# A change to a kernel

A Trainium2 kernel in raw Bass. Each change is traced through the code before it is run; then its result is given, and at the end why.

## The inputs

From the reference program:

~~~python
D_MODEL = 1024
BATCH = 1
SEQ = 512
DEPTH = 2
GRID_W = 64
CTX_LEN = 256
D_FF = 4 * D_MODEL
N_MOD = 6
MLA_HEADS = 8
QK_NOPE = 64
QK_ROPE = 32
QK_DIM = QK_NOPE + QK_ROPE
V_DIM = 64
MLA_WIDTH = MLA_HEADS * V_DIM
Q_LORA = 256
KV_LORA = 128
AXIS_DIM = QK_ROPE // 2
ROPE_THETA = 10000.0
Q_BLOCK = 128
SM_SCALE = 1.0 / math.sqrt(QK_DIM)
CONF_WIDTH = 256
CONF_K = 31
SC_WIDTH = 256
SC_K = 3
MIX_WIDTH = MLA_WIDTH + CONF_WIDTH + SC_WIDTH
Q_END = Q_LORA
KV_START = Q_END
KV_END = KV_START + KV_LORA
ROPE_END = KV_END + QK_ROPE
CONF_END = ROPE_END + 2 * CONF_WIDTH
IN_WIDTH = CONF_END + 3 * SC_WIDTH
EPS = 1e-6
DEPTH_2 = 1
HEAD_DIM = 64
ROPE_DIMS = HEAD_DIM // 4
ROPE_THETA_2 = 500000.0
NORM_EPS = 1e-6
NEG_INF = -1e30
NSA_HEADS = 8
NSA_KV_GROUPS = 2
NSA_Q_PER_KV = NSA_HEADS // NSA_KV_GROUPS
CMP_BLOCK = 32
CMP_STRIDE = 16
CMP_HIDDEN = 256
SLC_BLOCK = 64
SLC_TOPN = 16
FORCE_SCORE = 1e3
WIN = 512
NSA_QBLOCK = 64
DIL_PATTERNS = ((128, 1), (512, 4), (2048, 16))
def setup_inputs(seed=0):
    out = dict(first_inputs(seed))
    for name, value in second_inputs(seed + 1).items():
        if name != "x":
            out[name + "_2"] = value
    return out
def setup_inputs(seed=0):
    import zlib
    import numpy as np
    out = dict(_drawn_inputs(seed))
    spreads = {}
    factors = {'g_q': 4.124,
     'conf_dw_b': 3.534,
     'conf_ln_b': 4.733,
     'norm1_g_2': 4.546,
     'nsa_q_norm_2': 8.0,
     'nsa_k_norm_2': 8.0,
     'cmp_pe_k_2': 6.522,
     'dil_q_norm_2': 8.0,
     'dil_k_norm_2': 8.0,
     'cmp_pe_v_2': 6.922,
     'norm2_g_2': 8.0}
    for name, (base, spread) in spreads.items():
        noise = np.random.default_rng([zlib.crc32(name.encode()), seed]).standard_normal(out[name].shape)
        drawn = base * np.exp(spread * noise) if base else spread * noise
        out[name] = __import__('jax').numpy.asarray(drawn.astype(out[name].dtype))
    for name, factor in factors.items():
        out[name] = (out[name] * factor).astype(out[name].dtype)
    return out
~~~

## The kernel

This version passes the check below. Parts that the changes do not touch are left out, as marked.

~~~python
from contextlib import ExitStack
import numpy as np
import concourse.bass as bass
from concourse import mybir
ALU = mybir.AluOpType
ACT = mybir.ActivationFunctionType
AX = mybir.AxisListType
F32 = mybir.dt.float32
FR = mybir.dt.float32r
U32 = mybir.dt.uint32
EPS = 1e-6
NEG = -1e30
LAT = (0, 512)
MOMENTS = (0, 192, 512)
# ... lines 15 to 20 stand in the diff
C_N1, C_N2, C_QN, C_KN, C_DQ, C_DK = 0, 8, 16, 17, 20, 23
UW = 16 + 512 + 16 + 256 + 16
Z_KINDS = ["kv", "kr", "q0", "q1", "g0", "a0", "g1", "a1", "h0", "c0", "h1", "c1", "b0", "b1"]
Z2_KINDS = ["kvc0", "kvc1", "q0", "q1", "q2", "q3", "ks", "kw"]
NAT = [slice(128 * i, 128 * i + 128) for i in range(4)]
STRIDED = [slice(a, 512, 4) for a in range(4)]
PART_OF = {event: part for part, events in {
    "att_products": ("k_mm", "q_mm", "v_mm", "rot", "scores", "turned", "values", "pair", "turned_sums", "center"),
    "sparse_products": ("hid_mm", "hidt_mm", "kz_mm", "vcm_mm", "gate_mm", "bones", "rot2", "bs_mm", "bt_mm", "ns_mm", "nt_mm", "no_mm"),
# ... lines 30 to 36 stand in the diff
    "sparse_evicted": ("bs_exp", "ptc", "ns_exp", "ns_turned", "yn"),
    "dilated_evicted": ("mg", "ds_exp", "ds_turned", "yd"),
    "route_evicted": ("qp", "keys", "g_exp", "chosen", "g"),
    "mix_evicted": ("z_act", "m_hi", "y", "relu", "act_hi", "down0"),
    "peer_evicted": ("gelu", "w_hi", "pd0"),
# ... lines 42 to 48 stand in the diff
    "head_rows": ("rope_scaled", "rope_sin", "rope_cos", "rope_add", "blocks"),
    "sparse_rows": ("bs_masked", "bs_max", "bs_less", "bs_sum", "bs_recip", "bs_gate", "bs_gated", "bs_ready",
# ... lines 51 to 57 left out
class Signal:
    def __init__(self, sem, step):
        self.sem, self.step, self.value, self.at = sem, step, 0, {}
# ... lines 61 to 63 left out
class Engine:
    def __init__(self, k, e):
        self.k, self.e, self.seen, self.recent, self.split_to = k, e, {}, None, -1
    def wait_ge(self, name, key):
        if self.k.counting:
            return
        part = PART_OF.get(name, name)
        s = self.k.signals[part]
        value = s.at[name, key]
        if self.seen.get(part, 0) < value:
            self.seen[part] = value
            self.e.wait_ge(s.sem, value)
    def done(self, name, key, step=1):
        part = PART_OF.get(name, name)
        s = self.k.signals.get(part)
        if s is None:
            s = self.k.signals[part] = Signal(self.k.nc.alloc_semaphore(f"s_{part}"), step)
        s.value += step
        assert self.k.counting or s.at[name, key] == s.value, (name, key)
        s.at[name, key] = s.value
        if step == 1:
            self.recent = (name, key)
        return s.sem, step
# ... lines 87 to 94 left out
class Ring:
    def __init__(self, bufs):
        self.bufs, self.at = bufs, {}
        self.begin()
    def begin(self):
        self.free, self.held = [(i, ()) for i in range(len(self.bufs))], {}
    def take(self, eng, key, *ends):
        i, before = self.free.pop(0)
        for end in before:
            eng.wait_ge(*end)
        self.at[key] = self.bufs[i]
        if ends:
            self.free.append((i, ends))
        else:
            self.held[key] = i
        return self.bufs[i]
    def give(self, key, *ends):
        self.free.append((self.held.pop(key), ends))
    def of(self, key):
        return self.at.get(key, self.bufs[0])
class Linear:
    def __init__(self, name, nslab, K, ncol, segs, hh, hl, ready, ends, side=1, order=None):
        self.name, self.nslab, self.K, self.ncol, self.hh, self.hl = name, nslab, K, ncol, hh, hl
        self.segs = segs if callable(segs) else lambda c: segs
        self.ready, self.ends, self.side, self.order = ready, ends, side, order or list(range(K))
# ... lines 120 to 132 left out
class Room:
    def __init__(self, nc, at):
        self.nc, self.at = nc, at
    def tensor(self, name, shape, dt=F32):
# ... lines 137 to 139 left out
        t = self.nc.alloc_sbuf_tensor_at(name, shape, dt, offset=self.at)
        self.at += (size + 31) // 32 * 32
        return t
def memory(k, nc, io):
    base = Room(nc, (nc.sbuf_base + 63) // 64 * 64)
    new = base.tensor
# ... lines 146 to 151 stand in the diff
    k.WKV = nc.alloc_sbuf_tensor_at("WKV", [128, 1024], F32, offset=base.at)
    k.td = [new(f"TD{i}", [128, 768]) for i in range(2)]
    k.rs = [new(f"RS{i}", [128, 768]) for i in range(2)]
    k.epsc = new("epsc", [128, 1])
    k.ident = new("ident", [128, 128])
    k.ones = new("ones", [128, 128])
# ... lines 158 to 162 left out
    k.cols = [new(f"cols{i}", [128, 165]) for i in range(2)]
    k.MODs = [new(f"MODs{i}", [128, 48, 2]) for i in range(2)]
    k.mrow = [new(f"mrow{i}", [128, 256]) for i in range(2)]
    k.csil = new("csil", [128, 48])
    k.AB = new("AB", [128, 6, 8, 2])
# ... lines 168 to 176 left out
    k.U = new("U", [128, 2, UW])
    k.CH = new("CH", [128, 2, UW])
    k.g2 = [new(f"G2{i}", [128, 768]) for i in range(2)]
    k.AHm = nc.alloc_sbuf_tensor_at("AHm", [128, 4, 768], FR, offset=r.at)
    k.ALm = nc.alloc_sbuf_tensor_at("ALm", [128, 4, 768], FR, offset=r.at + 12288)
# ... lines 182 to 189 stand in the diff
    k.V = new("V", [128, 6, 512])
    k.qr = [new(f"QR{i}", [96, 768]) for i in range(2)]
# ... lines 192 to 280 left out
def plan_slabs(k, io):
    plan = []
    mods = [[("mod", l, s) for s in range(25)] for l in range(2)]
    k.mods = {}
    def put(name, i, src):
        plan.append((name, i, True, src))
    def mod(m):
        if m[2] < 24:
            plan.append((m[0:2], m[2], False, io["w_mod"][m[1], m[2]]))
    def woven(name, n, src, rest, each):
        for i in range(n):
            put(name, i, src(i))
            now = [rest.pop(0) for _ in range(min(each(i), len(rest)))]
# ... lines 294 to 301 stand in the diff
        woven(("w_o", l), 4, lambda s: io["w_o"][l, s], rest, lambda s: 1)
        rest = mods[1] if l == 0 else []
        for g in range(8):
            woven(("up", l, g), 2, lambda s: io["w1"][l, 2 * g + s], rest, lambda s: min(g, 1))
            woven(("down", l, g), 2, lambda s: io["w2"][l, 2 * g + s], rest, lambda s: min(g, 1))
    def plain(name, n, src):
# ... lines 308 to 331 left out
    k.slab_of = {(name, i): n for n, (name, i, _, _) in enumerate(plan)}
    k.split_at = [n for n, p in enumerate(plan) if p[2]]
    k.ordinal = {n: i for i, n in enumerate(k.split_at)}
    k.slab_end = {}
def both(l):
    return [LAT, CTX] if l == 0 else [LAT]
def which(s0):
    return 0 if s0 < 512 else 1
def landed_slab(n):
# ... lines 341 to 371 stand in the diff
    if n >= len(k.plan) or not k.plan[n][2] or n <= act.split_to or n in quarters_of(k):
        return
# ... lines 374 to 381 stand in the diff
        return
# ... lines 383 to 399 stand in the diff
        p = k.psum.take(pe, ("mod", l, s))
        w = place_of(k, n)[:, :].rearrange("p (k n) -> p k n", k=8)
        pe.wait_ge("csil", 0)
        pe.wait_ge(*landed_slab(n))
        for kk in range(8):
            q = 32 * (kk % 4)
            mm = pe.e.matmul(p[q:q + 32, 0:256], k.csil[:, 2 * kk:2 * kk + 32], w[:, kk, :], start=(kk < 4), stop=(kk >= 4),
                             tile_position=(0, q))
        mm.then_inc(*pe.done("mod_mm", (l, s)))
    for q in mod_closes(l, s):
        tensor_mod_close(k, pe, l, q)
def tensor_mod_close(k, pe, l, s):
# ... lines 412 to 418 stand in the diff
    if s == 24:
        return
# ... lines 421 to 432 stand in the diff
        vector_mod_close(k, dve, l, q)
def vector_mod_close(k, dve, l, s):
    p, o = k.psum.of(("mod", l, s)), B_MOD + 2 * s
    dve.wait_ge("mod_col", (l, s))
    m = k.MODs[l][:, 2 * s:2 * s + 2, :]
    dve.e.tensor_reduce(m, p[:, 512:768].rearrange("p (c g r) -> p c r g", c=2, g=4)[:, :, 0:2, :], AX.X,
                        ALU.add).then_inc(*dve.done("mod_sum", (l, s)))
    dve.wait_ge("mod_sum", (l, s))
    dve.e.tensor_tensor(
        m, m, k.cols[l][:, o:o + 2].rearrange("p (c v) -> p c v", v=1).broadcast_to([128, 2, 2]),
        ALU.add).then_inc(*dve.done("mod_set", (l, s)))
def vector_scales(k, dve, l, dst, m, g, plus):
    dve.wait_ge("mod_set", (l, 4 * m + 3))
    for v in range(2):
        dve.e.scalar_tensor_tensor(k.AB[:, dst, :, v], k.MODs[l][:, 8 * m:8 * m + 8, v], plus, k.cols[l][:, g:g + 8],
                                   ALU.add, ALU.mult).then_inc(*dve.done("scale", (l, dst, v)))
def vector_scale_squares(k, dve, l, d):
# ... lines 450 to 456 stand in the diff
        out = {}
# ... lines 458 to 464 stand in the diff
                n = k.slab_of[L.name, c // L.per]
                wh, wl = split_views(k, n, L.K)
                if c not in out:
                    out[c] = ring.take(pe, (L.name, c), *L.ends(c))
                if n not in quarters_of(k):
                    pe.wait_ge("slab_lo", n)
                k.slab_end[n] = (L.name, c)
                cs = slice(128 * (c % L.per), 128 * (c % L.per) + 128)
                for kk in part:
                    first, last = kk == L.order[0], kk == L.order[-1]
                    if n in quarters_of(k):
                        q = 4 * kk // L.K
                        pe.wait_ge("slab_lo", (n, q) if q < 3 else n)
                    pe.wait_ge(*L.ready(kk))
                    for (s0, sn) in L.segs(c):
                        o, z = out[c][:, s0:s0 + sn], slice(s0, s0 + sn)
                        pe.e.matmul(o, wh[:, kk, cs], L.hh[:, kk, z], start=first, stop=False)
                        pe.e.matmul(o, wh[:, kk, cs], L.hl[:, kk, z], start=False, stop=False)
                        mm = pe.e.matmul(o, wl[:, kk, cs], L.hh[:, kk, z], start=False, stop=last)
                if kk == L.order[-1]:
                    mm.then_inc(*pe.done("chunk", (L.name, c)))
        for c in g:
            yield c
        while mods:
            tensor_mod(k, pe, *mods.pop(0)[1:])
def scalar_linear(k, act, L):
    for begun, g in L.groups():
        mods = [m for s in begun for m in k.mods[L.name, s]] + (mods if not begun else [])
        for s in begun:
            scalar_split(k, act, k.slab_of[L.name, s])
# ... lines 495 to 502 left out
def vector_linear(k, dve, L):
    for begun, g in L.groups():
        mods = [m for s in begun for m in k.mods[L.name, s]] + (mods if not begun else [])
# ... lines 506 to 515 left out
def scalar_square(k, act, name, c, src, a, b, squares=None):
    t = (squares or k.TA).take(act, (name, c), ("stat", (name, c)))
    act.e.activation(t[:, a:b], src[:, a:b], ACT.Square).then_inc(*act.done("square", (name, c)))
def scalar_square_summed(k, act, name, c, src, a, b):
    t = k.TA.take(act, (name, c), ("sq_sum", (name, c + 1)) if c < 6 else ("stat", (name, c)))
    act.e.activation(t[:, a:b], src[:, a:b], ACT.Square).then_inc(*act.done("square", (name, c)))
def vector_square_sum(k, dve, name, c, a, b):
    t, before = k.TA.of((name, c)), k.TA.of((name, c - 1))
    dve.wait_ge("square", (name, c))
    if c > 1:
        dve.wait_ge("sq_sum", (name, c - 1))
    dve.e.tensor_tensor(t[:, a:b], t[:, a:b], before[:, a:b], ALU.add).then_inc(*dve.done("sq_sum", (name, c)))
def tensor_stat_sum(k, pe, name, segs, ring=None):
    ring = ring or k.psum
    p = ring.take(pe, ("stat", name), ("rstd_ln", name))
    for c in (6, 7):
        t = k.TA.of((name, c))
        pe.wait_ge(*(("sq_sum", (name, 6)) if c == 6 else ("square", (name, 7))))
        for (s0, sn) in segs:
            mm = pe.e.matmul(p[:, s0:s0 + sn], k.ones[:, :], t[:, s0:s0 + sn], start=(c == 6), stop=(c == 7))
        mm.then_inc(*pe.done("stat", (name, c)))
def tensor_stat(k, pe, name, c, n, segs, ring=None, squares=None, keep=False):
    ring, squares = ring or k.psum, squares or k.TA
    if c == 0:
        ring.take(pe, ("stat", name))
    p, t = ring.of(("stat", name)), squares.of((name, c))
    pe.wait_ge("square", (name, c))
    for (s0, sn) in segs:
        mm = pe.e.matmul(p[:, s0:s0 + sn], k.ones[:, :], t[:, s0:s0 + sn], start=(c == 0), stop=(c == n - 1))
    mm.then_inc(*pe.done("stat", (name, c)))
    if c == n - 1 and not keep:
        ring.give(("stat", name), ("rstd_ln", name))
def scalar_rstd(k, act, name, n, D, segs, ring, *ends):
    scalar_rstd_log(k, act, name, n, D, segs, ring, *ends)
    scalar_rstd_root(k, act, name, segs)
def scalar_rstd_log(k, act, name, n, D, segs, ring, *ends):
    a, b = span(segs)
    p = ring.of(("stat", name))
    r = k.RS.take(act, name, *ends)
    act.wait_ge("stat", (name, n - 1))
    act.e.activation(r[:, a:b], p[:, a:b], ACT.Ln, bias=k.epsc[:, 0:1], scale=1.0 / D).then_inc(*act.done("rstd_ln", name))
def scalar_rstd_root(k, act, name, segs):
    a, b = span(segs)
# ... lines 559 to 566 stand in the diff
            act.wait_ge("norm_t", (name, c, s0))
            for end in free:
                act.wait_ge(*end)
            if shift:
                act.e.activation(hh[:, c, z], t[:, z], ACT.Identity, bias=shift(c, s0)).then_inc(
# ... lines 572 to 578 stand in the diff
            z = slice(s0, s0 + sn)
            b = shift(c, s0) if shift else 0.0
            dve.wait_ge("norm_hi", (name, c, s0))
            for end in free:
                dve.wait_ge(*end)
            i = dve.e.scalar_tensor_tensor(hl[:, c, z], t[:, z], b, hh[:, c, z].bitcast(F32), ALU.add, ALU.subtract)
# ... lines 585 to 597 stand in the diff
    return "norm_t", (name, n - 1, segs[-1][0])
def scalar_y_squares(k, act, y, d, c, segs):
    a, b = span(segs)
    act.wait_ge("scale", (y[1], d, 1))
    over = ("sq_sum", (y, c + 1)) if c < 6 and d == 1 else ("moments", (y, c))
    t = k.TA.take(act, ("yy", y, c), over)
    act.e.activation(t[:, a:b], k.Y[:, c, a:b], ACT.Square).then_inc(*act.done("square", ("yy", y, c)))
    if c < 7 and d == 1:
        t = k.RS.take(act, ("gy", y, c), over)
        for (s0, sn) in segs:
            z, v = slice(s0, s0 + sn), which(s0)
            i = act.e.activation(t[:, z], k.Y[:, c, z], ACT.Square, scale=k.AB[:, d, c, v:v + 1])
        i.then_inc(*act.done("square", ("gy", y, c)))
def vector_xy(k, dve, y, d, c, segs):
    dve.wait_ge("scale", (y[1], d, 1))
    t = k.TD.take(dve, ("xy", y, c), ("sq_sum", (y, c + 1)) if c < 6 else ("moments", (y, c)))
    for (s0, sn) in segs:
# ... lines 615 to 619 left out
    i.then_inc(*dve.done("xy", (y, c)))
def vector_sums(k, dve, y, c, a, b, all_three):
    sums = (("xy", k.TD), ("yy", k.TA), ("gy", k.RS))
    dve.wait_ge("xy", (y, c))
    if all_three:
        dve.wait_ge("square", ("yy", y, c))
        dve.wait_ge("square", ("gy", y, c))
    if c > 1:
        dve.wait_ge("sq_sum", (y, c - 1))
    for kind, ring in sums if all_three else sums[0:1]:
        t, before = ring.of((kind, y, c)), ring.of((kind, y, c - 1))
        i = dve.e.tensor_tensor(t[:, a:b], t[:, a:b], before[:, a:b], ALU.add)
    i.then_inc(*dve.done("sq_sum", (y, c)))
def tensor_moments(k, pe, y, d, l, segs):
    p = k.psum.take(pe, ("moments", y), ("summed", y))
    pe.wait_ge("scale_sq", (l, d))
    for c in (6, 7):
        if c == 6:
            pe.wait_ge("sq_sum", (y, 6))
        for m, o in enumerate(MOMENTS):
            if c == 7:
                pe.wait_ge(*(("xy", (y, 7)) if m == 2 else ("square", ("yy", y, 7))))
            src = k.TD.of(("xy", y, c)) if m == 2 else k.RS.of(("gy", y, 6)) if m == 1 and c == 6 else k.TA.of(("yy", y, c))
            for (s0, sn) in segs:
                v, n, z = which(s0), sn // 4, o + s0 // 4
                w = k.AB[:, (4 + d // 2, d)[m - 1], 7, v:v + 1].broadcast_to([128, 32]) if c == 7 and m > 0 else k.ones[:, 0:32]
                for q in range(4):
                    mm = pe.e.matmul(p[32 * q:32 * q + 32, z:z + n], w, src[:, s0 + n * q:s0 + n * q + n],
                                     start=(c == 6 and m != 1 and s0 == 0), stop=(c == 7 and m > 0 and s0 == segs[-1][0]),
                                     tile_position=(0, 32 * q))
        mm.then_inc(*pe.done("moments", (y, c)))
def tensor_moment(k, pe, y, l, c, segs):
    p = k.psum.of(("moments", y))
    pe.wait_ge("scale_sq", (l, 3))
    pe.wait_ge("square", ("yy", y, c))
    for m, o in enumerate(MOMENTS if c > 5 else MOMENTS[0:2]):
        if m == 2:
            pe.wait_ge(*(("sq_sum", (y, 6)) if c == 6 else ("xy", (y, 7))))
        src = (k.TD.of(("xy", y, c)) if m == 2 else k.TA.of(("yy", y, c)))
        for (s0, sn) in segs:
# ... lines 660 to 667 left out
def tensor_rows(k, pe, names, i, segs):
    p, t = k.psum.take(pe, ("rows", names[i]), ("rstd", names[i])), k.TA.of(("roots", names[0]))
    pe.wait_ge(("inverse1", "inverse2")[i], names[0])
    n, o = sum(sn for _, sn in segs) // 4, 192 * (1 - i)
    for q in range(4):
        mm = pe.e.matmul(p[:, 256 * q:256 * q + n], k.ident[:, 32 * q:32 * q + 1].broadcast_to([128, 128]), t[:, o:o + n],
                         start=True, stop=True)
    mm.then_inc(*pe.done("rows_mm", names[i]))
def scalar_roots(k, act, names, segs, slab, ss):
# ... lines 677 to 684 left out
    act.e.activation(t[:, 576:576 + n], ss[:, 0:n], ACT.Sqrt, bias=k.epsc[:, 0:1],
                     scale=1.0 / 1024).then_inc(*act.done("root2", y))
    for name in names:
        r = k.RS.take(act, name, norm_end(name, 8, segs))
        act.wait_ge("rows_mm", name)
        rows = k.psum.of(("rows", name))[:, :].rearrange("p (q n) -> p q n", q=4)
        for (s0, sn) in segs:
            i = act.e.activation(r[:, s0:s0 + sn].rearrange("p (q n) -> p q n", q=4), rows[:, :, s0 // 4:(s0 + sn) // 4], ACT.Copy)
        i.then_inc(*act.done("rstd", name))
def vector_roots(k, dve, names, segs, xx, ss):
# ... lines 695 to 704 left out
    dve.e.scalar_tensor_tensor(u, p[:, MOMENTS[2]:MOMENTS[2] + n], 2.0, u, ALU.mult, ALU.add).then_inc(*dve.done("gains", (y, 1)))
# ... lines 706 to 708 left out
    dve.e.tensor_tensor(ss[:, 0:n], u, xx[:, 0:n], ALU.add).then_inc(*dve.done("summed", y))
    dve.wait_ge("root2", y)
    dve.e.reciprocal(t[:, 0:n], t[:, 576:576 + n]).then_inc(*dve.done("inverse2", y))
def vector_add_norm_split(k, dve, names, slab, segs, gain, scale, shift, hh, hl, *free):
# ... lines 713 to 715 left out
    def low(c):
        u = k.TD.of((x, c))
        for (s0, sn) in segs:
            z = slice(s0, s0 + sn)
            dve.wait_ge("norm_hi", (x, c, s0))
            for end in free:
                dve.wait_ge(*end)
            i = dve.e.scalar_tensor_tensor(hl[:, c, z], u[:, z], shift(c, s0) if shift else 0.0, hh[:, c, z].bitcast(F32),
                                           ALU.add, ALU.subtract)
        i.then_inc(*dve.done("norm_lo", (x, c)))
    def scaled(c):
        t = k.TD.take(dve, (y, c), ("x_new", (y, c)))
        dve.wait_ge("rstd", y)
        for (s0, sn) in segs:
# ... lines 730 to 732 left out
    def added(c):
        dve.wait_ge("norm_t", (y, c, segs[-1][0]))
        dve.e.tensor_tensor(k.X[:, c, a:b], k.X[:, c, a:b], k.TD.of((y, c))[:, a:b], ALU.add).then_inc(
# ... lines 736 to 739 left out
    for c in range(8):
        u = k.TD.take(dve, (x, c), ("norm_lo", (x, c)))
        dve.wait_ge("rstd", x)
        dve.wait_ge("x_new", (y, c))
        for (s0, sn) in segs:
            z = slice(s0, s0 + sn)
            dve.e.scalar_tensor_tensor(u[:, z], k.X[:, c, z], scale(c, s0), rx[:, z], ALU.mult, ALU.mult).then_inc(
# ... lines 747 to 752 left out
def vector_norm_in_place(k, dve, name, src, segs, gain, key):
    a, b = span(segs)
    r = k.RS.of(name)
    dve.wait_ge("rstd", name)
# ... lines 757 to 759 left out
def sync_start(k, sp, io):
    sp.e.dma_start(k.X[:, :, 0:512], io["xT"]).then_inc(*sp.landed("x_lat"))
    sp.e.dma_start(k.X[:, :, 512:768], io["ctxT"]).then_inc(*sp.landed("x_ctx"))
def pool_start(k, pool, io):
    pool.e.dma_start(k.ident[:, :], io["ident"]).then_inc(*pool.landed("ident"))
    pool.e.dma_start(k.ones[:, :], io["ones"]).then_inc(*pool.landed("ones"))
    for i in range(2):
        pool.e.dma_start(k.cols[i][:, :], io["cols"][i]).then_inc(*pool.landed(f"cols{i}"))
# ... lines 768 to 772 left out
def vector_start(k, dve):
    dve.e.memset(k.epsc[:, :], EPS).then_inc(*dve.done("eps", 0))
    dve.e.memset(k.csil[:, :], 0.0).then_inc(*dve.done("csil_zeroed", 0))
    dve.wait_ge("eps", 0)
    for name in ("cols0", "cols1", "cols2", "cosM", "sinM", "x_lat", "x_ctx"):
        dve.wait_ge(name, 0)
    dve.wait_ge("ident", 0)
    dve.e.tensor_tensor(k.fold[:, :], k.ident[:, 0:64], k.ident[:, 64:128], ALU.add).then_inc(*dve.done("fold", 0))
# ... lines 781 to 788 stand in the diff
    act.wait_ge("cols1", 0)
# ... lines 790 to 823 stand in the diff
    return lambda c, s0: k.MODs[l][:, 8 * m + c, which(s0):which(s0) + 1]
def padded(buf, c, s0, sn):
# ... lines 826 to 829 left out
def z_linear(k, l):
    return Linear(("w_in", l), 7, 8, 256, lambda c: [LAT, CTX] if c < 2 else both(l), k.HH, k.HL,
# ... lines 832 to 838 stand in the diff
                tensor_stat(k, pe, ("qn", l), j, 2, segs, None, k.ZS)
        if c == 7:
# ... lines 841 to 843 left out
            pe.e.matmul(p[0:96, 0:512], k.rotM[:, :], k.KR[:, 0:512], start=True, stop=True).then_inc(*pe.done("rot", (l, "k")))
def scalar_z(k, act, l):
# ... lines 846 to 853 stand in the diff
        kind, p = Z_KINDS[c], k.psum.of((L.name, c))
        if kind[0] in "ac":
# ... lines 856 to 858 left out
        act.wait_ge("chunk", (L.name, c))
# ... lines 860 to 880 left out
        if kind == "g1":
            rows = [(("kvn", l), 128, [LAT, CTX], ("kv_normed", l)), (("qn", l), 256, both(l), ("q_normed", l))]
            for name, D, segs, end in rows:
                scalar_rstd_log(k, act, name, 1 if D == 128 else 2, D, segs, k.psum, end)
            for name, D, segs, end in rows:
                scalar_rstd_root(k, act, name, segs)
def vector_z(k, dve, l):
    if l == 1:
# ... lines 889 to 900 stand in the diff
    L = z_linear(k, l)
    for c in vector_linear(k, dve, L):
# ... lines 903 to 909 left out
        dve.wait_ge("chunk", (L.name, c))
        dve.wait_ge("z_act", (l, Z_KINDS[c - 1]))
        dve.wait_ge("zeroed", (l, 1))
        for (s0, sn) in L.segs(c):
# ... lines 914 to 942 left out
    scored, turned, outs, pairs, head, done = [], [], [], [], [], 0
# ... lines 944 to 997 left out
def tensor_att(k, pe, l):
    segs = both(l)
    if l == 0:
        tensor_mod_close(k, pe, 0, 21)
    for kind, u in att_order(l):
# ... lines 1003 to 1027 left out
        elif kind == "values":
# ... lines 1029 to 1034 left out
            for b in range(nb):
                for half in range(2):
                    t = nb * half + b
                    mm = pe.e.matmul(o[64 * half:64 * half + 64, q0:q0 + 128], k.V[:, k0 // 128 + t, 64 * h:64 * h + 64],
                                     ptb[:, 128 * t:128 * t + 128], start=(b == 0), stop=(b == nb - 1),
                                     tile_position=(0, 64 * half))
# ... lines 1041 to 1043 left out
        elif kind == "pair":
# ... lines 1045 to 1047 left out
            for (s0, sn) in segs:
                for half in range(2):
                    mm = pe.e.matmul(p[64 * half:64 * half + 64, s0:s0 + sn], k.fold[:, :],
                                     k.OT.of((l, 2 * u + half))[:, s0:s0 + sn], start=True, stop=True,
                                     tile_position=(0, 64 * half))
# ... lines 1053 to 1055 left out
            for q in range(nq):
                for half in range(2):
                    n = nq * (2 * u + half) + q
                    mm = pe.e.matmul(p[64 * half:64 * half + 64, 128 * q:128 * q + 128],
                                     k.MX[:, 1, n:n + 1].broadcast_to([128, 64]), k.ident[:, :], start=True, stop=True,
                                     tile_position=(0, 64 * half))
# ... lines 1062 to 1082 left out
    segs = both(l)
# ... lines 1084 to 1087 left out
        for (s0, sn) in (LAT, CTX):
# ... lines 1089 to 1094 left out
        for (s0, sn) in segs:
# ... lines 1096 to 1104 left out
def scalar_att(k, act, l):
    segs = both(l)
    a, b = span(segs)
    act.wait_ge(*z_linear(k, l).end)
    for kind, u in att_order(l):
# ... lines 1110 to 1112 left out
        elif kind == "head":
            h, part = u
# ... lines 1115 to 1121 left out
            elif part == 1:
                qb = k.QR.take(act, (l, h), end)
                act.wait_ge("q_mm", (l, h))
                act.e.activation(qb[:, a:b], k.psum.of(("qh", l, h))[0:96, a:b], ACT.Copy,
                                 scale=SM).then_inc(*act.done("q_head", (l, h)))
# ... lines 1127 to 1168 left out
    segs = both(l)
# ... lines 1170 to 1272 left out
    return k.slab_of[name, max(i for n, i in k.slab_of if n == name)] + 2
def tensor_mix(k, pe, l):
    segs = both(l)
# ... lines 1276 to 1294 left out
    segs = both(l)
# ... lines 1296 to 1298 left out
        for (s0, sn) in segs:
# ... lines 1300 to 1305 left out
    L = o_linear(k, l)
# ... lines 1307 to 1324 left out
        U = up_linear(k, l, g)
# ... lines 1326 to 1351 left out
    segs = both(l)
# ... lines 1353 to 1356 left out
        dve.e.tensor_copy(k.ACC[:, 0:192], k.td[1][:, 256:448]).then_inc(*dve.done("xx_kept", 1))
    for c in range(4, 8):
        for (s0, sn) in segs:
# ... lines 1360 to 1369 left out
    L = o_linear(k, l)
# ... lines 1371 to 1382 left out
        U = up_linear(k, l, g)
# ... lines 1384 to 1508 left out
        for kk in range(8):
# ... lines 1510 to 1539 left out
    L = z2_linear(k)
# ... lines 1541 to 1551 left out
        p, rows = k.psn.take(pe, "gates", ("gate", 0)), k.GIT
# ... lines 1553 to 1558 left out
    L = z2_linear(k)
# ... lines 1560 to 1599 left out
    L = z2_linear(k)
# ... lines 1601 to 1649 left out
    elif i in (5, 6):
# ... lines 1651 to 1672 left out
    elif i in (4, 5, 6):
# ... lines 1674 to 1689 left out
    elif i in (5, 6):
# ... lines 1691 to 1745 left out
        L = dqk_linear(k, hp)
# ... lines 1747 to 1963 left out
    L = mg_linear(k)
# ... lines 1965 to 2131 left out
    def low(c):
        dve.wait_ge("um_hi", c)
        dve.e.scalar_tensor_tensor(k.HL2[:, c, :], k.UP[:, c, :], 0.5, k.HH2[:, c, :].bitcast(F32), ALU.mult,
                                   ALU.subtract).then_inc(*dve.done("um_lo", c))
# ... lines 2136 to 2168 left out
    L = q_linear(k)
# ... lines 2170 to 2402 left out
def sync_early(k, sp, io):
    route = route_order()
    base = k.slab_of[("u", 0), 0]
# ... lines 2406 to 2461 left out
        L = p_linear(k, g)
# ... lines 2463 to 2475 left out
        L = p_linear(k, g)
# ... lines 2477 to 2515 left out
def sync_late(k, sp, io):
    for n in range(k.slab_of[("u", NPRE - 1), 0] + 5, len(k.plan)):
        sync_send(k, sp, n)
    for c in range(8):
        if c >= 4:
            sp.wait_ge(f"out{c % 4}", c - 4)
        sp.wait_ge("x_out", c)
        sp.e.dma_start(io["out"][:, c, :], k.X[:, c, 0:512]).then_inc(*sp.landed(f"out{c % 4}", c))
    for c in range(4, 8):
        sp.wait_ge(f"out{c % 4}", c)
# ... lines 2526 to 2564 left out
def pool_program(k, pool, io):
# ... lines 2566 to 2572 left out
    pool_queries(k, pool, io)
    pool_early(k, pool, io)
# ... lines 2575 to 2581 stand in the diff
    sync_early(k, sp, io)
    sync_late(k, sp, io)
def rings(k):
    k.rings = []
    def ring(bufs):
        k.rings.append(Ring(bufs))
        return k.rings[-1]
    k.psum = ring(k.ps)
    k.psw, k.psn = ring(k.ps[0:2]), ring([p[:, z:z + 512] for p in k.ps[2:4] for z in (0, 512)])
    k.TA, k.TD, k.RS = ring(k.ta), ring(k.td), ring(k.rs)
# ... lines 2592 to 2599 left out
def build(nc, io):
# ... lines 2601 to 2605 left out
    for k.counting in (True, False):
        for ring in k.rings:
# ... lines 2608 to 2611 left out
        pe, act, dve, pool, sp = engines = [Engine(k, e) for e in queues]
# ... lines 2613 to 2674 left out
def lay_out(a):
# ... lines 2676 to 2682 left out
    cols = []
# ... lines 2684 to 2686 left out
        cols.append(np.concatenate([columns(a[n][l]) for n in ("g_pre_mix", "g_post_mix", "g_pre_mlp", "g_post_mlp", "g_q", "g_kv",
                                                              "conf_dw_b", "conf_ln_g", "conf_ln_b", "g_branch")]
                                   + [cw, sw, columns(a["b_mod"][l])], 1))
# ... lines 2690 to 2699 left out
    order = (ch(256) + list(range(320, 416)) + list(range(320, 352)) + ch(0) + ch(128)
# ... lines 2701 to 2710 left out
    order = half(512) + half(640) + half(576) + half(704)
# ... lines 2712 to 2767 left out
~~~

## The check

Each version is built for the chip and then run in the instruction-level simulator with its race detector on. The run must end, and the outputs must be finite and agree with the reference within bounds. A version can fail by a data race, a semaphore race, a deadlock, NaN or inf, wrong values, a read of memory that it has not written, or a refusal by the build. The simulator fills memory that was never written with NaN and refuses most reads of bytes that still belong to an earlier tile. The race detector takes semaphore waits and drains, with what follows from them, as order. Queue order serves between TensorE's matmuls and transposes, except in the row-tile case below; on another engine it does not order a compute instruction's write after an earlier compute instruction's read, whatever the distance. It also counts as data races, when nothing orders them, two engines on one PSUM bank and 32-partition quadrant, reads included; two matmuls from different row tiles of one tiling mode into one bank and quadrant; and two Pool instructions in which different Q7 cores both read or both write the same 16 partitions, the cores being counted from each operand's start partition. A wait on an engine's compute instruction covers its earlier compute instructions. Most reads of SBUF or PSUM bytes last written under another tensor's name are refused, padding included.

## Change 1, to the kernel above

~~~diff
--- before.py
+++ after.py
@@ -15,6 +15,7 @@
 CTX = (512, 256)
 SLAB = 2048
 NPRE = 22
+FIRST = (0, 4, 1, 5, 2, 6, 3, 7)
 SM = 1.0 / float(np.sqrt(np.float64(96)))
 G_PRE, G_POST, G_PRE2, G_POST2, G_Q, G_KV, DW_B, LN_G, LN_B, G_BR, CW, SW, B_MOD = (
     0, 8, 16, 24, 32, 34, 35, 37, 39, 41, 49, 111, 117)
@@ -30,7 +31,7 @@
     "dilated_products": ("ds_mm", "dt_mm", "do_mm"),
     "route_products": ("keys_mm", "chosen_mm", "g_mm"),
     "mod_products": ("mod_mm", "mod_col"),
-    "rms_rows": ("square", "rstd_ln", "xx", "rstd", "root1", "root2"),
+    "rms_rows": ("square", "rstd_ln", "xx", "roots", "rstd", "root1", "root2"),
     "sums": ("moments", "rows_mm"),
     "att_evicted": ("k_head", "q_head", "v", "p_exp", "p_turned", "o_out", "sum_rows", "silu"),
     "heads_evicted": ("kvc", "rope_raw", "rope_sq", "rope_ln", "rope_rstd", "vsw", "gate_rows", "gate", "dv", "hid_rows", "hid", "kz", "vcm"),
@@ -42,7 +43,7 @@
     "merge_evicted": ("y_hi", "um_hi"),
     "zeros": ("eps", "csil_zeroed", "fold", "zeroed", "kv_zeroed", "pc_zeroed", "kd_zeroed"),
     "scaled": ("scale", "scale_sq", "gains", "cols_scaled", "mod_sum", "mod_set"),
-    "normed": ("norm_t", "norm_lo", "x_new", "sq_sum", "xy", "inverse1", "inverse2", "summed", "xx_kept", "kv_normed", "q_normed", "branch"),
+    "normed": ("x_sq", "norm_t", "norm_lo", "x_new", "sq_sum", "xy", "inverse1", "inverse2", "summed", "xx_kept", "kv_normed", "q_normed", "branch"),
     "convolved": ("tap", "conv", "centered", "conf_normed"),
     "att_rows": ("row_max", "recip", "o_scaled", "rope_s", "rope_c", "roped", "kr_copy"),
     "mix_rows": ("z_dve", "m_lo", "relu_sq", "act_lo", "down"),
@@ -146,6 +147,7 @@
     k.X = new("X", [128, 8, 768])
     k.Y = new("Y", [128, 8, 768])
     k.stage = [new(f"stage{i}", [128, SLAB]) for i in range(2)]
+    at = base.at
     k.WH = [new(f"WH{i}", [128, SLAB], FR) for i in range(2)]
     k.WL = [new(f"WL{i}", [128, SLAB], FR) for i in range(2)]
     k.ta = [new(f"TA{i}", [128, 768]) for i in range(2)]
@@ -182,8 +184,8 @@
     h = Room(nc, z.at)
     k.HH = h.tensor("HH", [128, 8, 768], FR)
     k.HL = h.tensor("HL", [128, 8, 768], FR)
-    k.first = k.stage + [nc.alloc_sbuf_tensor_at(f"first{n}", [128, SLAB], F32, offset=z.at + 8192 * (n - 2))
-                         for n in range(2, 8)]
+    k.first = [nc.alloc_sbuf_tensor_at(f"first{n}", [128, SLAB], F32, offset=(at + 8192 + 16384 * n if n < 2 else
+                                                                          z.at + 8192 * (n - 2))) for n in range(8)]
     new = Room(nc, z.at).tensor
     k.WQ = new("WQ", [128, 2, 768])
     k.tda = [new(f"TDa{i}", [96, 512]) for i in range(2)]
@@ -294,8 +296,8 @@
             k.mods[name, i] = now
             for m in now:
                 mod(m)
-    for m in mods[0][0:8]:
-        mod(m)
+    for s in FIRST:
+        mod(mods[0][s])
     for l in range(2):
         rest = mods[0][8:] if l == 0 else []
         woven(("w_in", l), 7, lambda s: io["w_in"][l, s], rest, lambda s: 2)
@@ -341,31 +343,31 @@
     return f"first{n}" if n < 8 else f"slab{n % 2}", n
 def place_of(k, n):
     return k.first[n] if n < 8 else k.stage[n % 2]
+def buffer_free(k, o):
+    return ("chunk", k.slab_end[k.split_at[o - 2]]) if o >= 2 else ("mod_mm", (0, FIRST[1]))
 def sync_send(k, sp, n):
     if n >= len(k.plan):
         return
     name, i, split, src = k.plan[n]
-    if n in (8, 9):
-        sp.wait_ge("mod_mm", (0, n - 8))
-    elif n >= 10:
+    if n >= 10:
         if k.plan[n - 2][2]:
             sp.wait_ge("slab_lo", n - 2)
         else:
             sp.wait_ge("mod_mm", k.plan[n - 2][0][1:] + (k.plan[n - 2][1],))
     sp.e.dma_start(place_of(k, n)[:, 0:src.shape[-1]], src).then_inc(*sp.landed(*landed_slab(n)))
 def quarters_of(k):
-    return [k.slab_of[name] for name in ((("down", 0, 0), 0), (("down", 1, 0), 0), (("w_in", 1), 2), ("win2", 2))]
+    return [k.slab_of[name] for name in ((("w_in", 0), 0), (("down", 0, 0), 0), (("down", 1, 0), 0), (("w_in", 1), 2), ("win2", 2))]
 def scalar_split_quarter(k, act, n, i):
     act.split_to = n
     o, z = k.ordinal[n], slice(512 * i, 512 * i + 512)
     act.wait_ge(*landed_slab(n))
-    act.wait_ge("chunk", k.slab_end[k.split_at[o - 2]])
+    act.wait_ge(*buffer_free(k, o))
     act.e.activation(k.WH[o % 2][:, z], k.stage[n % 2][:, z], ACT.Copy).then_inc(*act.done("slab_hi", (n, i)))
 def vector_split_quarter(k, dve, n, i):
     dve.split_to = n
     o, z = k.ordinal[n], slice(512 * i, 512 * i + 512)
     dve.wait_ge("slab_hi", (n, i))
-    dve.wait_ge("chunk", k.slab_end[k.split_at[o - 2]])
+    dve.wait_ge(*buffer_free(k, o))
     dve.e.tensor_tensor(k.WL[o % 2][:, z], k.stage[n % 2][:, z], k.WH[o % 2][:, z].bitcast(F32),
                         ALU.subtract).then_inc(*dve.done("slab_lo", n if i == 3 else (n, i)))
 def scalar_split(k, act, n):
@@ -374,8 +376,7 @@
     act.split_to = n
     w, o = k.plan[n][3].shape[-1], k.ordinal[n]
     act.wait_ge(*landed_slab(n))
-    if o >= 2:
-        act.wait_ge("chunk", k.slab_end[k.split_at[o - 2]])
+    act.wait_ge(*buffer_free(k, o))
     act.e.activation(k.WH[o % 2][:, 0:w], k.stage[n % 2][:, 0:w], ACT.Copy).then_inc(*act.done("slab_hi", n))
 def vector_split(k, dve, n):
     if n >= len(k.plan) or not k.plan[n][2] or n <= dve.split_to or n in quarters_of(k):
@@ -383,17 +384,16 @@
     dve.split_to = n
     w, o = k.plan[n][3].shape[-1], k.ordinal[n]
     dve.wait_ge("slab_hi", n)
-    if o >= 2:
-        dve.wait_ge("chunk", k.slab_end[k.split_at[o - 2]])
+    dve.wait_ge(*buffer_free(k, o))
     dve.e.tensor_tensor(k.WL[o % 2][:, 0:w], k.stage[n % 2][:, 0:w], k.WH[o % 2][:, 0:w].bitcast(F32),
                         ALU.subtract).then_inc(*dve.done("slab_lo", n))
 def split_views(k, n, K):
     i, w = k.ordinal[n] % 2, k.plan[n][3].shape[-1]
     return (k.WH[i][:, 0:w].rearrange("p (k n) -> p k n", k=K), k.WL[i][:, 0:w].rearrange("p (k n) -> p k n", k=K))
 def mod_closes(l, s):
-    if s == 0 or (l, s) in ((0, 8), (0, 22)):
-        return []
-    return [6, 7] if (l, s) == (0, 7) else [s - 1]
+    return [] if s == 0 or (l, s) == (0, 22) or (l == 0 and s <= 8) else [s - 1]
+def mod_turn(l, s):
+    return FIRST.index(s) if l == 0 and s < 8 else s
 def tensor_mod(k, pe, l, s):
     if s < 24:
         n = k.slab_of[("mod", l), s]
@@ -412,7 +412,7 @@
     p = k.psum.of(("mod", l, s))
     pe.wait_ge("mod_row", (l, s))
     for j in range(2):
-        mm = pe.e.transpose(p[:, 512 + 128 * j:640 + 128 * j], k.mrow[s % 2][:, 128 * j:128 * j + 128], k.ident[:, :])
+        mm = pe.e.transpose(p[:, 512 + 128 * j:640 + 128 * j], k.mrow[mod_turn(l, s) % 2][:, 128 * j:128 * j + 128], k.ident[:, :])
     mm.then_inc(*pe.done("mod_col", (l, s)))
     k.psum.give(("mod", l, s), ("mod_set", (l, s)))
 def scalar_mod(k, act, l, s):
@@ -421,12 +421,12 @@
     scalar_split(k, act, k.slab_of[("mod", l), s] + 1)
     p = k.psum.of(("mod", l, s))
     act.wait_ge("mod_mm", (l, s))
-    if (l, s) >= (0, 2):
-        act.wait_ge("mod_col", (l, s - 2) if s >= 2 else (l - 1, s + 22))
-    act.e.activation(k.mrow[s % 2][:, :], p[:, 0:256], ACT.Copy).then_inc(*act.done("mod_row", (l, s)))
+    i = mod_turn(l, s)
+    if (l, i) >= (0, 2):
+        before = (l, i - 2) if i >= 2 else (l - 1, i + 22)
+        act.wait_ge("mod_col", (0, FIRST[before[1]]) if before < (0, 8) else before)
+    act.e.activation(k.mrow[mod_turn(l, s) % 2][:, :], p[:, 0:256], ACT.Copy).then_inc(*act.done("mod_row", (l, s)))
 def vector_mod(k, dve, l, s):
-    if (l, s) == (0, 6):
-        vector_split(k, dve, 8)
     if s < 24:
         vector_split(k, dve, k.slab_of[("mod", l), s] + 1)
     for q in mod_closes(l, s):
@@ -450,7 +450,7 @@
     dve.wait_ge("scale", (l, d, 1))
     dve.e.tensor_tensor(k.AB[:, 4 + d // 2, :, :], k.AB[:, d, :, :], k.AB[:, d, :, :], ALU.mult).then_inc(
         *dve.done("scale_sq", (l, d)))
-def tensor_linear(k, pe, L, ring=None):
+def tensor_linear(k, pe, L, ring=None, between=None):
     ring = ring or k.psum
     for begun, g in L.groups():
         mods = [m for s in begun for m in k.mods[L.name, s]] + (mods if not begun else [])
@@ -458,7 +458,9 @@
         each = len(g) > 1 and (L.K == 8 or len(g) == 4)
         parts = [L.order] if len(g) == 1 else [[kk] for kk in L.order] if each else [L.order[:-1], L.order[-1:]]
         for part in parts:
-            if len(g) == 2 and len(part) == 1 and part[0] == L.order[L.K // 2]:
+            if between and g[0] == 0:
+                between(k, pe, part[0])
+            if len(g) == 2 and len(part) == 1 and part[0] == L.order[6 if between else L.K // 2]:
                 while mods:
                     tensor_mod(k, pe, *mods.pop(0)[1:])
             for c in g:
@@ -559,8 +561,10 @@
     r = k.RS.of(name)
     act.wait_ge("rstd_ln", name)
     act.e.activation(r[:, a:b], r[:, a:b], ACT.Exp, scale=-0.5).then_inc(*act.done("rstd", name))
-def scalar_norm_split(k, act, name, n, segs, shift, hh, *free):
+def scalar_norm_split(k, act, name, n, segs, shift, hh, *free, between=None):
     for c in range(n):
+        if between:
+            between(k, act, c)
         for (s0, sn) in segs:
             z = slice(s0, s0 + sn)
             t = k.TD.of((name, c))
@@ -572,7 +576,7 @@
                     *act.done("norm_hi", (name, c, s0)))
             else:
                 act.e.activation(hh[:, c, z], t[:, z], ACT.Copy).then_inc(*act.done("norm_hi", (name, c, s0)))
-def vector_norm_split(k, dve, name, src, segs, scale, shift, hh, hl, *free):
+def vector_norm_split(k, dve, name, src, segs, scale, shift, hh, hl, *free, between=None):
     def low(c):
         t = k.TD.of((name, c))
         for (s0, sn) in segs:
@@ -585,13 +589,17 @@
         i.then_inc(*dve.done("norm_lo", (name, c)))
     r = k.RS.of(name)
     for c, s in enumerate(src):
+        early = between and c > 0 and c % 2 == 0
+        if early:
+            low(c - 1)
+            between(k, dve, c)
         t = k.TD.take(dve, (name, c), ("norm_lo", (name, c)))
         dve.wait_ge("rstd", name)
         for (s0, sn) in segs:
             z = slice(s0, s0 + sn)
             dve.e.scalar_tensor_tensor(t[:, z], s[:, z], scale(c, s0), r[:, z], ALU.mult, ALU.mult).then_inc(
                 *dve.done("norm_t", (name, c, s0)))
-        if c > 0:
+        if c > 0 and not early:
             low(c - 1)
     low(len(src) - 1)
 def norm_end(name, n, segs):
@@ -781,8 +789,27 @@
     for t in (k.U, k.CH):
         op = dve.e.memset(t[:, :, :], 0.0)
     op.then_inc(*dve.done("zeroed", (0, 1)))
-    for s in range(8):
-        vector_mod(k, dve, 0, s)
+    for c in range(1, 8, 2):
+        t = k.TD.take(dve, ("x_sq", c), ("stat", (("x", 0), c)))
+        dve.e.tensor_tensor(t[:, :], k.X[:, c, :], k.X[:, c, :], ALU.mult).then_inc(*dve.done("x_sq", c))
+    vector_first_pair(k, dve, 0)
+    for i in range(2):
+        vector_split_quarter(k, dve, 8, i)
+def vector_first_pair(k, dve, j):
+    z = slice(2 * j, 2 * j + 2)
+    for s in (j, 4 + j):
+        vector_mod_close(k, dve, 0, s)
+    dve.wait_ge("mod_set", (0, 4 + j))
+    for v in range(2):
+        op = dve.e.scalar_tensor_tensor(k.AB[:, 0, z, v], k.MODs[0][:, 8 + 2 * j:10 + 2 * j, v], 1.0,
+                                        k.cols[0][:, G_PRE + 2 * j:G_PRE + 2 * j + 2], ALU.add, ALU.mult)
+    op.then_inc(*dve.done("scale", (0, 0, j)))
+def vector_first(k, dve, c):
+    if c == 2:
+        for i in (2, 3):
+            vector_split_quarter(k, dve, 8, i)
+    vector_first_pair(k, dve, c // 2)
+    dve.wait_ge("scale", (0, 0, c // 2))
 def scalar_start(k, act):
     act.wait_ge("eps", 0)
     act.wait_ge("cols0", 0)
@@ -790,34 +817,70 @@
     act.wait_ge("cT", 0)
     act.wait_ge("csil_zeroed", 0)
     act.e.activation(k.csil[:, 0:16], k.cT[:, :, :].rearrange("p k v -> p (k v)"), ACT.Silu).then_inc(*act.done("csil", 0))
+    act.e.preload_act_table_set("natural_log")
     act.wait_ge("x_lat", 0)
     act.wait_ge("x_ctx", 0)
-    for c in range(8):
+    for c in range(0, 8, 2):
         scalar_square(k, act, ("x", 0), c, k.X[:, c, :], 0, 768)
-        if c % 2 == 1:
-            scalar_mod(k, act, 0, c // 2)
-    scalar_rstd(k, act, ("x", 0), 8, 1024, [LAT, CTX], k.psum, norm_end(("x", 0), 8, [LAT, CTX]))
+    p = k.psum.of(("stat", ("x", 0)))
+    t, r = k.RS.take(act, "xx", ("xx_kept", 0)), k.RS.take(act, ("x", 0), norm_end(("x", 0), 8, [LAT, CTX]))
+    act.wait_ge("stat", (("x", 0), 7))
+    act.e.activation(t[:, 192:384], p[:, 0:192], ACT.Ln, bias=k.epsc[:, 0:1], scale=1.0 / 1024).then_inc(
+        *act.done("rstd_ln", ("x", 0)))
+    act.wait_ge("rstd_ln", ("x", 0))
+    act.e.activation(t[:, 192:384], t[:, 192:384], ACT.Exp, scale=-0.5).then_inc(*act.done("roots", 0))
+    scalar_mod(k, act, 0, 0)
     scalar_mod(k, act, 0, 4)
-    r, p = k.RS.take(act, "xx", ("xx_kept", 0)), k.psum.of(("stat", ("x", 0)))
+    act.wait_ge("rows_mm", ("x", 0))
+    rows = k.psum.of(("rows", ("x", 0)))[:, :].rearrange("p (q n) -> p q n", q=4)
     for (s0, sn) in (LAT, CTX):
-        for q in range(4):
-            z, n = slice(32 * q, 32 * q + 32), sn // 4
-            i = act.e.activation(r[z, s0 // 4:s0 // 4 + n], p[z, s0 + n * q:s0 + n * q + n], ACT.Copy)
-    i.then_inc(*act.done("xx", 0))
-    scalar_mod(k, act, 0, 5)
-    scalar_split(k, act, 8)
-    for s in (6, 7):
+        i = act.e.activation(r[:, s0:s0 + sn].rearrange("p (q n) -> p q n", q=4), rows[:, :, s0 // 4:(s0 + sn) // 4], ACT.Copy)
+    i.then_inc(*act.done("rstd", ("x", 0)))
+    for i in range(2):
+        scalar_split_quarter(k, act, 8, i)
+    act.e.activation(t[:, 0:192], p[:, 0:192], ACT.Copy).then_inc(*act.done("xx", 0))
+def scalar_first(k, act, c):
+    if c == 2:
+        for i in (2, 3):
+            scalar_split_quarter(k, act, 8, i)
+    for s in ((), (1,), (5, 2), (6,), (3,), (7,), (), ())[c]:
         scalar_mod(k, act, 0, s)
+    act.wait_ge("mod_set", (0, c // 2))
 def tensor_start(k, pe):
+    name = ("x", 0)
     pe.wait_ge("ident", 0)
     pe.wait_ge("ones", 0)
+    p = k.psum.take(pe, ("stat", name))
     for c in range(8):
-        tensor_stat(k, pe, ("x", 0), c, 8, [LAT, CTX], keep=True)
-        if c % 2 == 1:
-            tensor_mod(k, pe, 0, c // 2)
-    for s in range(4, 8):
+        t = k.TD.of(("x_sq", c)) if c % 2 else k.TA.of((name, c))
+        pe.wait_ge(*(("x_sq", c) if c % 2 else ("square", (name, c))))
+        for (s0, sn) in (LAT, CTX):
+            n, z = sn // 4, s0 // 4
+            for q in range(4):
+                mm = pe.e.matmul(p[32 * q:32 * q + 32, z:z + n], k.ones[:, 0:32], t[:, s0 + n * q:s0 + n * q + n],
+                                 start=(c == 0 and s0 == 0), stop=(c == 7 and s0 > 0), tile_position=(0, 32 * q))
+        mm.then_inc(*pe.done("stat", (name, c)))
+    for s in (0, 4):
         tensor_mod(k, pe, 0, s)
-    k.psum.give(("stat", ("x", 0)), ("xx", 0))
+    for s in (0, 4):
+        tensor_mod_close(k, pe, 0, s)
+    k.psum.give(("stat", name), ("xx", 0))
+    p = k.psum.take(pe, ("rows", name), ("rstd", name))
+    pe.wait_ge("roots", 0)
+    for q in range(4):
+        mm = pe.e.matmul(p[:, 256 * q:256 * q + 192], k.ident[:, 32 * q:32 * q + 1].broadcast_to([128, 128]),
+                         k.RS.of("xx")[:, 192:384], start=True, stop=True)
+    mm.then_inc(*pe.done("rows_mm", name))
+    tensor_mod(k, pe, 0, 1)
+    tensor_mod_close(k, pe, 0, 1)
+    tensor_mod(k, pe, 0, 5)
+def tensor_first(k, pe, kk):
+    closed = {1: 5, 2: 2, 3: 6, 4: 3, 5: 7}
+    begun = {1: 2, 2: 6, 3: 3, 4: 7}
+    if kk in closed:
+        tensor_mod_close(k, pe, 0, closed[kk])
+    if kk in begun:
+        tensor_mod(k, pe, 0, begun[kk])
 def gain_of(k, d):
     return lambda c, s0: k.AB[:, d, c, which(s0):which(s0) + 1]
 def shift_of(k, l, m):
@@ -832,7 +895,7 @@
                   lambda kk: ("norm_lo", (("x", l), kk)), lambda c: [z_event(l, Z_KINDS[c])], 4 if l else 2)
 def tensor_z(k, pe, l):
     segs = both(l)
-    for c in tensor_linear(k, pe, z_linear(k, l)):
+    for c in tensor_linear(k, pe, z_linear(k, l), None, None if l else tensor_first):
         if c == 6:
             tensor_stat(k, pe, ("kvn", l), 0, 1, [LAT, CTX], None, k.ZS)
             for j in range(2):
@@ -846,8 +909,7 @@
     if l == 1:
         act.wait_end("layer0", "pe")
     else:
-        act.wait_ge("mod_set", (0, 7))
-        scalar_norm_split(k, act, ("x", 0), 8, [LAT, CTX], shift_of(k, 0, 0), k.HH)
+        scalar_norm_split(k, act, ("x", 0), 8, [LAT, CTX], shift_of(k, 0, 0), k.HH, between=scalar_first)
     L = z_linear(k, l)
     for c in scalar_linear(k, act, L):
         a, b = span(L.segs(c))
@@ -889,12 +951,10 @@
         dve.wait_end("layer0", "pe", "act")
         dve.e.memset(k.U[:, :, :], 0.0).then_inc(*dve.done("zeroed", (l, 0)))
         dve.e.memset(k.CH[:, :, :], 0.0).then_inc(*dve.done("zeroed", (l, 1)))
-    if l == 0:
-        vector_scales(k, dve, 0, 0, 1, G_PRE, 1.0)
-        dve.wait_ge("scale", (0, 0, 1))
-        dve.wait_ge("mod_set", (0, 7))
+    else:
+        dve.wait_ge("scale", (0, 0, 0))
         vector_norm_split(k, dve, ("x", 0), [k.X[:, c, :] for c in range(8)], [LAT, CTX], gain_of(k, 0), shift_of(k, 0, 0),
-                          k.HH, k.HL)
+                          k.HH, k.HL, between=vector_first)
         dve.wait_ge("xx", 0)
         dve.wait_ge("norm_lo", (("x", 0), 7))
         dve.e.tensor_copy(k.td[1][:, 256:448], k.RS.of("xx")[:, 0:192]).then_inc(*dve.done("xx_kept", 0))
@@ -2575,7 +2635,7 @@
     pool_late(k, pool, io)
 def sync_program(k, sp, io):
     sync_start(k, sp, io)
-    for n in (0, 1, 2, 3, 4, 5, 8, 6, 7):
+    for n in (0, 1, 8, 2, 3, 4, 5, 6, 7):
         sync_send(k, sp, n)
     for n in range(9, k.slab_of[("u", 0), 0] + 3):
         sync_send(k, sp, n)
~~~

### Trace

1. Hunks in the diff's order.
 - `FIRST` is new. "roots" joins rms_rows and "x_sq" joins normed.
 - `first0` and `first1` move onto the WH/WL area.
 - The plan sends the first eight mods in `FIRST` order.
 - `buffer_free` replaces the `o >= 2` test. The sends of slabs 8 and 9 lose their wait.
 - `quarters_of` gains slab 8.
 - `mod_closes` is empty for layer 0 up to s = 8. `mrow` is indexed by `mod_turn`.
 - `tensor_linear` gets `between`. The norm-split functions get it too.
 - `vector_start`, `scalar_start` and `tensor_start` are rewritten: four squares move to VectorE, and the statistic goes to a quadrant layout with a "rows" broadcast.
 - `vector_first`, `scalar_first` and `tensor_first` weave mods 1, 5, 2, 6, 3, 7 into the first norm and the first z group. These mods use `k.psum` slots.
 - Slab 8 is sent third.

2. Slab placement. `at` is the address of WH0, so WH1 is at +8192, WL0 at +16384 and WL1 at +24576. `first0` is at `at + 8192` (WH1) and `first1` at `at + 24576` (WL1). Can WH1 be overwritten before mod 0 has read it? Ordinal 0 (slab 8) writes WH0 and WL0. Ordinal 1 writes WH1 and WL1 behind `("mod_mm", (0, FIRST[1]))`, which is mod 4. PE issues mods 0 and 4 in that order, and a wait on the later one covers the earlier. `stage[0]` and `stage[1]` are now free for slabs 8 and 9 from the start, so dropping their wait is sound.

3. Quarters of slab 8. `z` is 512 columns, two kk of 256. PE waits `("slab_lo", (n, q))` with q = 4*kk//8, so kk 0,1 take q0 and kk 6,7 take the key `n`. `sync_send(10)` waits `slab_lo` 8, which quarter 3 signals. Consistent.

4. `mrow` turns. Turn 2 (s=1) waits `mod_col` (0,0). Turn 5 (s=6) waits that of FIRST[3] = 5. (0,8) waits FIRST[6] = 3, (0,10) waits (0,8), and (1,0) waits (0,22). Scalar order is 0, 4, 1, 5, 2, 6, 3, 7, the same as PE order. The parity of the two buffers holds.

5. Small rings. TD gets four `x_sq` takes and then eight norm takes, so chunk 7 is still in `td[1]`, and `xx_kept` waits for `norm_lo` 7. RS takes "xx" in slot 0 and ("x",0) in slot 1, each with its own end. The Ln result in `[192:384]` is waited on before the Exp, and PE waits `roots`. These close.

6. Statistic matmuls. All use K = 128 and differ only in column tile, as `tile_position=(0, 32 * q)` shows. `start` is set only at c == 0 and s0 == 0, clearing each quadrant once. The CTX columns 128:192 then find clear bits and overwrite, as the Trainium skill's PSUM page says a matmul without `first_mm` does.

7. PSUM slots in `tensor_start`. `k.psn` cuts `k.ps[2:4]` into 512-column halves, and `rows` uses columns up to 1024, which is two banks per buffer. Eight banks therefore give four slots. `Ring.take` pops the head. With ends it appends the slot to `free` at once; without ends it holds the slot until `give`.
 - stat takes 0, mod 0 takes 1, mod 4 takes 2: free [3].
 - closes of 0 and 4, then the give of stat: free [3, 1, 2, 0].
 - rows takes 3 and re-appends it with `rstd`: [1, 2, 0, 3].
 - mod 1 takes 1 and its close returns it: [2, 0, 3, 1].
 - mod 5 takes 2 and holds it: [0, 3, 1].

 Every wait so far has a producer that can run: ACT makes `mod_row` for 0 and 4 before it waits `rows_mm`, and it copies mod 1 in `scalar_first(1)`, after norm chunk 0.

8. First z group, kk = 0. For slab 8 `per` is 2, and the group must hold more than one chunk for `between` to be called per kk at all. With `g` = [0, 1], each chunk does `ring.take(pe, (L.name, c), *L.ends(c))`, and the ends are `[z_event(l, Z_KINDS[c])]`.
 - chunk 0 takes slot 0 (waits `xx`), re-appended with the z event of "kv": [3, 1, 0z].
 - chunk 1 takes slot 3 (waits `rstd`), re-appended with that of "kr": [1, 0z, 3z].

 Both accumulations are open until kk = 7.

9. kk = 1. `tensor_first(1)` closes 5: [1, 0z, 3z, 2]. It begins mod 2, which pops slot 1 and waits `mod_set` (0,1). VectorE gives that in `vector_first(2)`, after `low(1)` and slab quarters 2 and 3, whose `slab_hi` ACT issues first in `scalar_first(2)`. No cycle yet: [0z, 3z, 2].

10. kk = 2. `tensor_first(2)` closes 2: [0z, 3z, 2, 1]. It then begins mod 6, whose `k.psum.take` pops the head, slot 0 with its end. So PE must wait for the z event of "kv" here. Can that event come? It frees chunk 0's slot, and `scalar_z` reads chunks behind `act.wait_ge("chunk", (L.name, c))`. `chunk` is signalled only under `if kk == L.order[-1]`, that is at kk = 7 on this same PE queue, behind the wait. ACT also cannot get that far: `scalar_first(3)` needs `mod_mm` (0,6), which is this blocked matmul. The body of `z_event` is left out, but it must follow a read of the finished chunk to free the slot.

11. Could another slot be popped instead? Slots 2 and 1 were returned later and stand behind 0z and 3z, and the ring pops only from the front. The initial rotation does not matter: with mod 5 held, only one slot stands ahead of chunk 0's when the chunks are taken, so the second later take meets it. `wait_ge` skips only values already in `seen`, and PE has not waited for this one. The counting pass skips all waits, so emission still finishes.

12. For comparison, the earlier code took just two mods inside this group, at kk = 4, and two slots stood ahead of the chunks, so the z ends were not reached. The new weave takes 2, 6, 3, 7 and then the group's own mods. Before that point nothing else fails: the placement, quarter waits, `mrow` turns and statistic order all closed. The fault is certain on every schedule: PE waits on an eviction of a chunk that it has not finished, while ACT waits for mod 6 and VectorE for ACT. The forecast is a deadlock at mod 6 in the first z group.

Verdict before the run: it deadlocks (chance of passing: 4 in 100).

### Result

The version failed with a data race.

~~~text
RaceCondition: Single-core race (core 0)
WRITE(HH_90) without proper synchronization with prior op READ(first2_94) which is PE instruction #89, but this WRITE is only synchronized with PE instructions through #88.
Prior Instruction I-279 :  PE Matmult wait:S[s_first2]>=16 out=[dt.float32@ps1_set:[[1024, 32], [1, 256]]] in=[dt.float32@first2_94_set:[[2048, 128], [1, 256]], dt.float32@csil_75_set:[[48, 128], [1, 32]]] start_tensor_calc=True stop_tensor_calc=False tile_size=(128, 32) tile_position=(0, 0) 
Current Instruction I-19988 : ACT Activation wait:S[s_normed]>=5 out=[dt.float32r@HH_90_set:[[6144, 128], [1, 512]]] in=[dt.float32@TD0_60_set:[[768, 128], [1, 512]], dt.float32@MODs0_71_set:[[96, 128], [1, 1]], 1, 0] func=ActivationFunctionType.Identity  update:S[s_norm_hi]++1
  F
~~~

## Trying a fix

PE #89 is the first matmul of mod 1: 64 statistic, 16 mod, 4 transpose and 4 row matmuls precede it. It reads `first2`, which shares `z.at` with HH. ACT's write of HH chunk 0 is ordered only through #88, because `scalar_norm_split` now starts before `scalar_mod` 1. The old wait on `mod_set` (0,7) went with the weave. The same slip hits HL: `first5`, `first6`, `first7` hold mods 6, 3, 7 under HL chunks 0, 2, 5, yet `tensor_first` reads the first two after PE has waited for HL 1 and 2. Waits alone would close a cycle, and step 10's slot deadlock stands behind. So PE must issue these mods before the group takes slots, with waits per region; ACT and VectorE keep their weave.

~~~diff
--- before.py
+++ after.py
@@ -811,4 +811,6 @@
     vector_first_pair(k, dve, c // 2)
     dve.wait_ge("scale", (0, 0, c // 2))
+    if c < 6:
+        dve.wait_ge("mod_mm", (0, 3 if c == 2 else 7))
 def scalar_start(k, act):
     act.wait_ge("eps", 0)
@@ -876,10 +878,13 @@
     tensor_mod(k, pe, 0, 5)
 def tensor_first(k, pe, kk):
-    closed = {1: 5, 2: 2, 3: 6, 4: 3, 5: 7}
-    begun = {1: 2, 2: 6, 3: 3, 4: 7}
-    if kk in closed:
-        tensor_mod_close(k, pe, 0, closed[kk])
-    if kk in begun:
-        tensor_mod(k, pe, 0, begun[kk])
+    if kk > 0:
+        return
+    tensor_mod(k, pe, 0, 2)
+    tensor_mod(k, pe, 0, 6)
+    tensor_mod_close(k, pe, 0, 5)
+    tensor_mod(k, pe, 0, 3)
+    tensor_mod(k, pe, 0, 7)
+    for s in (2, 6, 3, 7):
+        tensor_mod_close(k, pe, 0, s)
 def gain_of(k, d):
     return lambda c, s0: k.AB[:, d, c, which(s0):which(s0) + 1]
@@ -910,5 +915,5 @@
         act.wait_end("layer0", "pe")
     else:
-        scalar_norm_split(k, act, ("x", 0), 8, [LAT, CTX], shift_of(k, 0, 0), k.HH, between=scalar_first)
+        scalar_norm_split(k, act, ("x", 0), 8, [LAT, CTX], shift_of(k, 0, 0), k.HH, ("mod_mm", (0, 1)), between=scalar_first)
     L = z_linear(k, l)
     for c in scalar_linear(k, act, L):
@@ -955,5 +960,5 @@
         dve.wait_ge("scale", (0, 0, 0))
         vector_norm_split(k, dve, ("x", 0), [k.X[:, c, :] for c in range(8)], [LAT, CTX], gain_of(k, 0), shift_of(k, 0, 0),
-                          k.HH, k.HL, between=vector_first)
+                          k.HH, k.HL, ("mod_mm", (0, 6)), between=vector_first)
         dve.wait_ge("xx", 0)
         dve.wait_ge("norm_lo", (("x", 0), 7))
~~~

HH chunk 0 waits for mod 1, and ACT already takes mods 5 and 2 before HH chunk 2. HL 0, 2 and 5 wait for mods 6, 3 and 7. Mods 3 and 7 need `mod_set` of 1 and 5, given before VectorE waits on them. All slots are given back before the chunks take two, leaving two for mods 8 and 9. The risks are the left-out `groups` and an unseen race in the rewritten start. Chance of passing: 77 in 100.

The patched version passed the check.

The pass confirms that the patched order leaves no race or deadlock in the simulator; it was not run on a chip. The patch cures the fault. It gives up the PE part of the weave: mods 2, 6, 3 and 7 and their closes now precede the first z matmul. The wait for mod 7 at c = 4 comes before `low(4)`, though `low(5)` is the first to need it. No hunk was tested alone, and the unpatched run reported the race, so no run shows the deadlock of steps 8 to 11.

## Why change 1 failed

Where two buffers share bytes, a write through one must be ordered after the last read of those bytes through the other. The printed offsets and the race message decide this case. The earlier kernel had the same overlay, and both ACT and VectorE waited for `mod_set` (0, 7) before the norm split, which covered the matmuls of all eight mods. A chip is exposed too, because the Trainium skill calls engines independent and unsynchronised access to the same memory a real hazard. No run on a chip shows wrong values from it.

The trace in hindsight. Step 2 went wrong. It tested only `first0` and `first1`, though the printed offsets lay `first2` to `first4` over `HH` and `first5` to `first7` over `HL`. It never asked what the removed `act.wait_ge("mod_set", (0, 7))` had guarded. Step 12's claim "Before that point nothing else fails: the placement" is therefore false.

Step 7's slots hold: the message shows mod 1 writing `ps1`. The deadlock of steps 8 to 11 recounts the same: at kk = 2 mod 6 would pop chunk 0's slot with its z end. That recount takes the first group as chunks 0 and 1, which the left-out `groups` decides. No run shows the deadlock; the race reported is at the first HH write, which comes before it. The patched version lacks that order: PE returns the slots of all eight mods before chunks 0 and 1 take theirs.

To carry over. When a change weaves a consumer loop into a norm and drops one wide wait, list every buffer laid over the norm's output and check that the waits left before each chunk's write cover the last readers of the bytes under that chunk.
